# A change to a kernel

A Trainium2 kernel in Tile. Each change is traced through the code before it is run; then its result is given, and at the end why.

## The inputs

From the reference program:

~~~python
D_MODEL = 1024
BATCH = 1
SEQ = 512
DEPTH = 1
HEAD_DIM = 64
NSA_HEADS = 8
NSA_KV_GROUPS = 2
NSA_REP = NSA_HEADS // NSA_KV_GROUPS
SB_HEADS = 8
CMP_BLOCK = 32
CMP_STRIDE = 16
CMP_HIDDEN = 2 * HEAD_DIM
SEL_BLOCK = 64
SEL_TOPK = 8
WINDOW = 512
Q_BLOCK = 128
SEL_Q_CHUNK = 64
D_FF = -(-8 * D_MODEL // (3 * 256)) * 256
RMS_EPS = 1e-6
NEG_INF = -1e30
FORCE_PRIORITY = 1e4
ATTN_SCALE = 1.0 / math.sqrt(HEAD_DIM)
NSA_Q_DIM = NSA_HEADS * HEAD_DIM
NSA_KV_DIM = 6 * NSA_KV_GROUPS * HEAD_DIM
NSA_GATE_DIM = 3 * NSA_HEADS
SB_QKV_DIM = 3 * SB_HEADS * HEAD_DIM
MERGE_DIM = 2 * D_MODEL
D_IN = NSA_Q_DIM + NSA_KV_DIM + NSA_GATE_DIM + SB_QKV_DIM + MERGE_DIM
IN_SPLITS = (NSA_Q_DIM, NSA_Q_DIM + NSA_KV_DIM, NSA_Q_DIM + NSA_KV_DIM + NSA_GATE_DIM,
             NSA_Q_DIM + NSA_KV_DIM + NSA_GATE_DIM + SB_QKV_DIM)
PLE_DIM = 256
EPS = 1e-6
GM_WIDTH = 512
GM_GROUPS = 8
GM_CHUNK = 128
HG_HEADS = 4
HG_KEY = 128
HG_VAL = 128
HG_CHUNK = 64
HG_KW = HG_HEADS * HG_KEY
def setup_inputs(seed=0):
    out = dict(first_inputs(seed))
    for name, value in second_inputs(seed + 1).items():
        if name != "x":
            out[name + "_2"] = value
    return out
def setup_inputs(seed=0):
    import zlib
    import numpy as np
    out = dict(_drawn_inputs(seed))
    spreads = {}
    factors = {'cmp_pos_k': 53.061,
     'cmp_pos_v': 7.907,
     'gm_ln_g_2': 23.106,
     'gm_ln_b_2': 41.564,
     'hg_lb_param_2': 21.746,
     'g_ple_2': 6.163}
    for name, (base, spread) in spreads.items():
        noise = np.random.default_rng([zlib.crc32(name.encode()), seed]).standard_normal(out[name].shape)
        drawn = base * np.exp(spread * noise) if base else spread * noise
        out[name] = __import__('jax').numpy.asarray(drawn.astype(out[name].dtype))
    for name, factor in factors.items():
        out[name] = (out[name] * factor).astype(out[name].dtype)
    return out
~~~

## The kernel

This version passes the check below. Parts that the changes do not touch are left out, as marked.

~~~python
import itertools
from contextlib import ExitStack
import numpy as np
import concourse.bass as bass
import concourse.bacc as bacc
import concourse.tile as tile
from concourse import mybir
from concourse.bass_utils import run_bass_kernel_spmd
F32 = mybir.dt.float32
F32R = mybir.dt.float32r
BF16 = mybir.dt.bfloat16
I32 = mybir.dt.int32
# ... lines 13 to 16 left out
P = 128
S = 512
D = 1024
KT = D // P
HD = 64
NCMP = 31
DFF = 2816
FT = DFF // P
FH = FT // 2
EPS = 1e-6
NE = 32
SLOTS = 64
BIG = 1e32
RING = 1024
FULL = slice(0, S)
HALVES = (slice(0, S // 2), slice(S // 2, S))
LNEXP = "natural_log_exp_and_others"
SIGM = "sigmoid_and_others"
SILU = "silu_and_others"
GELU = "gelu_apprx_tanh_and_others"
COLS = ["c", "g_mix", "g_ffn", "g_fin", "b_ada", "g_mix2", "g_ffn2", "g_ple", "g_fin2", "lb"]
# ... lines 38 to 46 stand in the diff
    i = np.arange(P)
    a = np.zeros((P, NCST), np.float32)
    def put(n, v):
        a[:, KO[n]:KO[n] + v.shape[1]] = v
    put("ident", np.eye(P))
    put("negones", -np.ones((P, P)))
    d = 384 + i[:, None] - np.arange(512)[None, :]
    put("dist", np.where(d >= 0, -d, -BIG))
    t = np.arange(4)[None, :, None] * P + i[:, None, None]
    e = np.arange(NCMP)[None, None, :] * 16 + 31
    put("cdist", np.where(t - e >= 0, e - t, -BIG).reshape(P, -1))
# ... lines 58 to 63 stand in the diff
def _cols(v):
    return np.ascontiguousarray(v.reshape(-1, P).T)
def _tiles(w, c=P):
    k, m = w.shape
    return np.ascontiguousarray(w.reshape(k // P, P, m // c, c).transpose(2, 1, 0, 3))
def _halves(w):
    m = w.shape[1]
    return np.ascontiguousarray(w.reshape(2, 4, P, m // 256, 256).transpose(3, 0, 2, 1, 4))
def _layout(a):
    o = {}
    o["cst"], o["tri"] = _constants()
    o["x"] = np.ascontiguousarray(a["x"][0].T.reshape(KT, P, S).transpose(1, 0, 2))
    o["cols"] = np.concatenate([
        _cols(a["c"][0]), _cols(a["norm_mix_g"][0]), _cols(a["norm_ffn_g"][0]), _cols(a["norm_final_g"]),
        _cols(a["b_ada"][0]), _cols(a["g_mix_2"][0]), _cols(a["g_ffn_2"][0]), _cols(a["g_ple_2"][0]),
        _cols(a["g_final_2"]), _cols(a["hg_lb_param_2"].reshape(-1))], axis=1)
    o["w_ada"] = _halves(a["w_ada"][0])
    w = a["w_in"][0]
    q, kv, gate, sb, merge = (w[:, s:e] for s, e in ((0, 512), (512, 1280), (1280, 1304), (1304, 2840), (2840, 4888)))
    q = q.reshape(D, 2, 4, HD).transpose(0, 2, 1, 3).reshape(D, 512)
    o["w_in"] = _tiles(np.concatenate([kv[:, 0:256], kv[:, 256:384], kv[:, 512:640], q, sb[:, :1024]], axis=1))
    o["w_vg"] = np.concatenate([kv[:, 384:512], kv[:, 640:768], gate], axis=1).reshape(KT, P, 280).transpose(1, 0, 2)
    o["w_v"] = _halves(sb[:, 1024:])
    o["w_merge"] = _tiles(merge)
    o["cmp_w1"] = np.stack([a["cmp_w1_k"][0].reshape(2, 8, P, P).transpose(0, 2, 1, 3),
                            a["cmp_w1_v"][0].reshape(2, 8, P, P).transpose(0, 2, 1, 3)])
    o["cmp_pos"] = np.concatenate([a["cmp_pos_k"][0].reshape(16, P).T, a["cmp_pos_v"][0].reshape(16, P).T], axis=1)
    o["cmp_w2"] = np.concatenate([a["cmp_w2_k"][0], a["cmp_w2_k"][0], a["cmp_w2_v"][0]], axis=1)
    pa = a["w_proj_a"][0].reshape(2, 4, HD, D).transpose(1, 0, 2, 3).reshape(512, D)
    o["w_proj"] = np.concatenate([_tiles(pa), _tiles(a["w_proj_b"][0])], axis=2)
# ... lines 94 to 100 left out
    o["w_in2"] = _tiles(np.concatenate([hf, hq, u], axis=1))
    o["w_v2"] = np.ascontiguousarray(np.concatenate([hi, og, v], axis=1).reshape(4, 2, P, 3, 512).transpose(3, 0, 2, 1, 4))
    o["w_merge2"] = _tiles(gg)
    o["rows"] = np.stack([a["gm_ln_g_2"][0], a["gm_ln_b_2"][0], a["hg_norm_g_2"][0]])
    o["w_sp"] = a["gm_w_sp_2"][0].transpose(2, 0, 1)
    o["b_sp"] = a["gm_b_sp_2"][0].reshape(4, 2, P).transpose(1, 0, 2)
    o["w_proj2"] = np.concatenate([_tiles(a["w_up_a_2"][0]), _tiles(a["w_up_b_2"][0])], axis=2)
    o["w_out2"] = _tiles(a["w_out_2"][0])
    wr = np.concatenate([a["w_grp_2"][0], a["w_exp_2"][0]], axis=1)
    o["w_route"] = wr.reshape(KT, P, 36).transpose(1, 0, 2)
    o["w1"] = a["w1_2"][0].reshape(NE, 2, 4, P, 512).transpose(0, 1, 3, 2, 4)
    o["w3"] = a["w3_2"][0].reshape(NE, 2, 4, P, 512).transpose(0, 1, 3, 2, 4)
    o["w2"] = a["w2_2"][0].reshape(NE, 2, 2, P, D).transpose(0, 1, 3, 2, 4)
# ... lines 114 to 116 left out
    return {k: np.ascontiguousarray(v) for k, v in o.items()}
class _InOrder:
    def __init__(self, tc, eng):
        self.tc, self.eng, self.last = tc, eng, None
        self.order = mybir.DependencyInfo(mybir.DependencyClass.NoSync, mybir.DependencyReason.DATA)
    def _put(self, i):
        if self.last:
            self.tc.add_manual_dep(i.ins, self.last, self.order)
        self.last = i.ins.name
    def matmul(self, *a, **k):
        self._put(self.eng.matmul(*a, **k))
    def transpose(self, *a, **k):
        self._put(self.eng.transpose(*a, **k))
class _Cat:
    def __init__(self, tiles):
        self.tiles = tiles
    def __getitem__(self, i):
        return self.tiles[i[1] // 4][:, i[1] % 4]
def build(tc, A, out, probe=None, stop=None):
# ... lines 136 to 138 left out
def _build(ctx, tc, nc, A, out, probe, stop):
    banks = None
    V, SC, G, T = nc.vector, nc.scalar, nc.gpsimd, nc.tensor
    const = ctx.enter_context(tc.tile_pool(name="const", bufs=1))
    ring = ctx.enter_context(tc.tile_pool(name="ring", bufs=1))
    acts = ctx.enter_context(tc.tile_pool(name="acts", bufs=1))
    small = ctx.enter_context(tc.tile_pool(name="small", bufs=1))
    ps = ctx.enter_context(tc.tile_pool(name="ps", bufs=1, space=PSUM))
    cst = const.tile([P, NKEPT], F32, name="cst")
# ... lines 148 to 151 left out
    G.memset(ones, 1.0)
    eps = const.tile([P, 1], F32, name="eps")
    G.memset(eps, EPS)
    epsq = const.tile([P, 1], F32, name="epsq")
    G.memset(epsq, EPS * EPS)
    def K(n):
        t, o = (cst, KO[n]) if KO[n] < NKEPT else (csta, KO[n] - NKEPT)
        return t[:, o:o + CSTN[CSTS.index(n)]]
    def C(n, i=0, w=1):
        return cols[:, CO[n] + i:CO[n] + i + w]
    ident = K("ident")
    def mm_ps(name="mm"):
        return ps.tile([P, S], F32, tag="mm", bufs=2, name=name)
    def s_ps(name="sps"):
        return ps.tile([P, S], F32, tag="s", bufs=3, name=name)
    def z_ps(name="zps"):
        return ps.tile([P, S], F32, tag="z", bufs=2, name=name)
    def o_ps(name="ops"):
        return ps.tile([P, S], F32, tag="o", bufs=1, name=name)
    wide = itertools.cycle([mm_ps, mm_ps, z_ps, z_ps])
    narrow = itertools.cycle([mm_ps])
    banks = wide
    group, gate = [], []
    order = mybir.DependencyInfo(mybir.DependencyClass.NoSync, mybir.DependencyReason.DATA)
    def table(name):
        i = SC.preload_act_table_set(name)
        for a in group:
            tc.add_manual_dep(i.ins, a, order)
        group.clear()
        gate[:] = [i.ins.name]
    def act(*a, **k):
        i = SC.activation(*a, **k)
        if gate:
            tc.add_manual_dep(i.ins, gate[0], order)
            group.append(i.ins.name)
    def tmp(name="tmp"):
        return small.tile([P, S], F32, tag="tmp", bufs=4, name=name)
    def tmp_r(name):
        return small.tile([P, S], F32R, tag="tmp", bufs=4, name=name)
    def line(name, dt=F32):
        return small.tile([P, S], dt, tag="row", bufs=3, name=name)
    def load(ap, raw=None):
        _, kt, c = ap.shape
        if raw is None:
            raw = ring.tile([P, 1024], F32, tag="raw", bufs=3, name="raw")
        r = raw[:, :kt * c].rearrange("p (k c) -> p k c", k=kt)
        nc.sync.dma_start(r, ap)
        return r
    def loadw(ap):
        return split(load(ap))
    def split_to(h, l, src, copy=SC.copy, sub=V.tensor_sub):
        last_split[:] = copy(h, src).ins, sub(l, src, h.bitcast(F32)).ins
    last_split = []
    def split(r, copy=SC.copy, sub=V.tensor_sub, pool=ring, bufs=3):
        _, kt, c = r.shape
        w = [pool.tile([P, 1024], F32R, tag=t_, bufs=bufs, name=t_)[:, :kt * c].rearrange("p (k c) -> p k c", k=kt)
             for t_ in ("wh", "wl")]
        split_to(*w, r, copy, sub)
        return w
    def mm3(pt, ah, al, bh, bl, first, last):
        T.matmul(pt, ah, bh, start=first, stop=False)
        T.matmul(pt, ah, bl, start=False, stop=False)
        T.matmul(pt, al, bh, start=False, stop=last)
    def fm_first(ws, x, parts=(FULL,)):
        pts = [b("fm") for b, _ in zip((mm_ps, mm_ps, z_ps), ws)]
        tiles = list(zip(ws, pts))
        for cs in parts:
# ... lines 219 to 223 left out
        return pts
    def fm(w, x, k0=0, kt=KT, cs=FULL):
        (wh, wl), (xh, xl) = w, x
        pt = next(banks)("fm")[:, :cs.stop - cs.start]
        for k in range(kt):
            mm3(pt, wh[:, k0 + k], wl[:, k0 + k], xh[:, k][:, cs], xl[:, k][:, cs], k == 0, k == kt - 1)
        return pt
    def fm_last(w, x, kt, done, after, m0=0, n=3):
        for m in range(m0, KT - n):
            done(m, fm(loadw(w(m)), x, 0, kt), FULL)
        ws = [loadw(w(m)) for m in range(KT - n, KT)]
        for cs in HALVES:
            for m in range(KT - n, KT):
                done(m, fm(ws[m - KT + n], x, 0, kt, cs), cs)
# ... lines 238 to 257 left out
    def pair(w, x, c):
# ... lines 259 to 261 left out
        s1, s2 = (sum_w()[:, :2 * n * P].rearrange("p (k c) -> p k c", c=P) for _ in range(2))
        G.tensor_add(s1[:, :n], r2[:, :n], r2[:, n:])
        G.tensor_sub(s1[:, n:], s1[:, :n], r1[:, :n])
        G.tensor_sub(s2[:, :n], r1[:, :n], r2[:, :n])
        G.tensor_sub(s2[:, n:], r1[:, n:], s1[:, n:])
        b1, b2 = (split_sum(t_) for t_ in (s1, s2))
        a2 = split_w22(r2[:, n:])
        def mul(pt, wt, k0, b, first=True):
            for k in range(n):
                xh, xl = b(k)
                for i, (a_, b_) in enumerate(((wt[0], xh), (wt[0], xl), (wt[1], xh))):
                    T.matmul(pt, a_[:, k0 + k], b_, start=(first and k + i == 0), stop=(k == n - 1 and i == 2),
                             skip_group_check=True)
        u = tmp("u")
        p1, p6 = mm_ps("p1")[:, t1], z_ps("p6")[:, t1]
        p5, p7, p3 = (s_ps(n_)[:, t1] for n_ in ("p5", "p7", "p3"))
# ... lines 278 to 280 left out
        SC.copy(u[:, t1], p1)
# ... lines 282 to 325 left out
        p = mul(z_ps("p3"), split(r12), x.part(1, 1))
        V.tensor_add(c12, u4, p)
    def tm(ws, x, done):
# ... lines 329 to 331 left out
        for some in ((0,), (1,), (2, 3)):
            pts = [next(banks)("tm")[:, :rows[0][0].shape[1]] for _ in some]
# ... lines 334 to 340 left out
    def step(it, n=1):
        for _ in range(n):
            next(it, None)
    def sq_add(acc, ap, first, scale=1.0, eng=V):
# ... lines 345 to 352 left out
    def rstd(acc, cs=FULL, r=None, bias=eps):
        pt = s_ps("ss")[:, cs]
# ... lines 355 to 359 left out
    def hilo(pool, name, kt, c=S, **kw):
# ... lines 361 to 364 left out
    def split_act(dst, k, src, cs=FULL, eng=V):
        SC.copy(dst[0][:, k][:, cs], src)
        eng.tensor_sub(dst[1][:, k][:, cs], src, dst[0][:, k][:, cs].bitcast(F32))
    def normed(h, r, gain, shift, cs, ks=range(KT), q=None):
# ... lines 369 to 383 left out
    silb = small.tile([P, KT, 32], F32, tag="tmp", bufs=4, name="silb")
# ... lines 385 to 392 left out
        pt = s_ps("adaps")
# ... lines 394 to 415 left out
        pt = s_ps("adaps")
# ... lines 417 to 440 left out
    with tc.tile_pool(name="firstw", bufs=1) as firstw:
        with tc.tile_pool(name="first", bufs=1) as first:
# ... lines 443 to 468 left out
    mix = phase.enter_context(tc.tile_pool(name="mix", bufs=1))
# ... lines 470 to 473 left out
    work = workp.enter_context(tc.tile_pool(name="work", bufs=2))
# ... lines 475 to 499 left out
    negones = work.tile([P, P], F32R, bufs=1, name="negones")
    V.tensor_copy(negones, K("negones"))
# ... lines 502 to 507 left out
    for i in range(2):
        pt = fms[i]
        raw = tmp("kc")
# ... lines 511 to 525 left out
    def compress(i):
        pt = z_ps("cps")
# ... lines 528 to 548 left out
        pt = s_ps("ctr")
        T.transpose(pt[:, :62], gel, ident[:62, :62])
        gt = work.tile([P, 62], F32, tag="gelt", bufs=1, name="gelt")
        V.tensor_copy(gt, pt[:, :62])
        for g in range(2):
            pt = s_ps("cps2")
            gs = gt[:, g * NCMP:g * NCMP + NCMP]
# ... lines 556 to 573 left out
    def proj_vsw():
        w = [loadw(A["w_vg"][:, k:min(k + 3, KT)]) for k in range(0, KT, 3)]
        def done(t, pt):
            V.tensor_copy(vsw[:, t], pt[:, :256])
            act(gates[:, t], pt[:, 256:], AF.Exp, scale=-1.0)
# ... lines 579 to 594 left out
        V.tensor_tensor(sc.rearrange("p t n -> p (t n)"), pc[:, :4 * NCMP], K("cdist"), ALU.add)
        V.reduce_max(mx, sc, axis=AX.X)
        V.tensor_tensor(sc, sc, mx.unsqueeze(2).to_broadcast([P, 4, NCMP]), ALU.subtract)
        act(sc, sc, AF.Exp, scale=2.0 ** -(head + 1))
        V.reduce_sum(sm, sc, axis=AX.X)
        V.reciprocal(sm, sm)
        V.tensor_tensor(sm, sm, gates[:, :, head * 3], ALU.mult)
        V.tensor_tensor(sm[:, 0:1], sm[:, 0:1], K("rowok"), ALU.mult)
# ... lines 603 to 605 left out
        pt = s_ps("ptr")
# ... lines 607 to 611 left out
    def softmax_tok(j, g, b):
# ... lines 613 to 616 left out
        pr = []
# ... lines 618 to 623 left out
            V.tensor_tensor_reduce(out=p, in0=pt[:, :n], in1=K("dist")[:, S - n:], scale=1.0, scalar=-3e38,
                                   op0=ALU.add, op1=ALU.max, accum_out=mx[:, t:t + 1])
# ... lines 626 to 655 left out
    def nsas():
        todo, po, pts = [], None, {}
# ... lines 658 to 682 left out
            ps_[g] = work.tile([P, 384], F32, tag="sum", name="sum")
# ... lines 684 to 727 left out
        for i, _ in enumerate(f(j)):
# ... lines 729 to 749 left out
        for _ in it:
# ... lines 751 to 757 left out
    mix = phase.enter_context(tc.tile_pool(name="mixb", bufs=1))
    nslot = 6
    def slot(name, dt=F32):
        return mix.tile([P, 4, S], dt, tag="slot", bufs=nslot, name=name)
# ... lines 762 to 770 left out
    def merge_out(wm, wp, branches, yf, y, early=()):
        for m in range(KT):
            ada_next(2)
            gs = []
# ... lines 775 to 785 left out
        ts_ = [mix.tile([P, 4, S], F32R, tag="slot", bufs=nslot, name="y") for _ in range(4)]
# ... lines 787 to 794 left out
    def done(m, pt, cs):
        V.scalar_tensor_tensor(X[:, m, cs], pt, mod[:, 16 + m:17 + m], X[:, m, cs], ALU.mult, ALU.add)
        sq_add(acc[:, cs], X[:, m, cs], m == 0)
# ... lines 798 to 829 left out
    def done(m, pt, cs):
        V.scalar_tensor_tensor(X[:, m, cs], pt, mod[:, 40 + m:41 + m], X[:, m, cs], ALU.mult, ALU.add)
        q = acc[:, cs] if m == 0 else tmp("sq")[:, cs]
        SC.activation(q, X[:, m, cs], AF.Square)
        if m == 0:
            V.tensor_scalar(acc2[:, cs], q, geps[:, m:m + 1], None, ALU.mult)
        else:
            V.scalar_tensor_tensor(acc2[:, cs], q, geps[:, m:m + 1], acc2[:, cs], ALU.mult, ALU.add)
            G.tensor_add(acc[:, cs], acc[:, cs], q)
# ... lines 839 to 842 left out
    def down(m, pt, k0, kn, w=None, cs=FULL):
        wh, wl = loadw(A["w_down"][m][:, k0:k0 + kn]) if w is None else w
# ... lines 845 to 849 left out
    for m in range(KT):
        if m < KT - 2:
            pt = next(banks)("fm")
            for k0, kn in ((0, 8), (8, 8), (16, 6)):
                down(m, pt, k0, kn)
            done(m, pt, FULL)
    pts = [next(banks)("fm") for _ in range(2)]
    for i in range(2):
        for k0 in (0, 8):
            down(KT - 2 + i, pts[i], k0, 8)
    ws = [loadw(A["w_down"][KT - 2 + i][:, 16:22]) for i in range(2)]
    for cs in HALVES:
        for i in range(2):
            down(KT - 2 + i, pts[i], 16, 6, ws[i], cs)
            done(KT - 2 + i, pts[i][:, cs], cs)
# ... lines 865 to 868 left out
    rout = phase.enter_context(tc.tile_pool(name="rout", bufs=1))
    mix = phase.enter_context(tc.tile_pool(name="mix2", bufs=1))
    ns, na = 8, 3
    def slot(name, dt=F32, tag="slot"):
        return mix.tile([P, 4, S], dt, tag=tag, bufs={"slot": ns, "aux": na}[tag], name=name)
    def aux(name, dt=F32):
        return slot(name, dt, "aux")
    bounds = const.tile([P, 64], F32, name="bounds")
    G.memset(bounds, float(np.finfo(np.float32).max))
    for i in range(2):
        b_ = bounds[64 * i:64 * i + 64]
        G.affine_select(out=b_, in_=b_, pattern=[[1, 64]], compare_op=ALU.is_ge, fill=0.0, base=0,
                        channel_multiplier=-1)
    scanm = line("scanm").rearrange("p (a b) -> p a b", a=8)
    G.memset(scanm, 1.0)
    G.memset(scanm[:, :, 0:1], 0.0)
    bsp = line("bsp").rearrange("p (j t) -> p j t", j=4)
    for i in range(2):
        nc.sync.dma_start(bsp[64 * i:64 * i + 64], A["b_sp"][i:i + 1].to_broadcast([64, 4, P]))
    lbs = mix.tile([P, 4, 4], F32, name="lbs")
    l0, l1, mxl = C("lb", 0, 4), C("lb", 4, 4), lbs[:, 3]
    V.tensor_tensor(mxl, l0, l1, ALU.max)
    V.tensor_tensor(lbs[:, 0], l0, mxl, ALU.subtract)
    V.tensor_tensor(lbs[:, 1], l1, mxl, ALU.subtract)
    act(lbs[:, 0:2], lbs[:, 0:2], AF.Exp)
    V.tensor_tensor(lbs[:, 2], lbs[:, 0], lbs[:, 1], ALU.add)
    V.reciprocal(lbs[:, 2], lbs[:, 2])
    V.tensor_tensor(lbs[:, 0], lbs[:, 0], lbs[:, 2], ALU.mult)
    V.tensor_scalar(lbs[:, 1], lbs[:, 0], -1.0, 1.0, ALU.mult, ALU.add)
    qd, ki, kt_, iv = slot("qd"), slot("ki"), slot("ke"), slot("iv")
    dec = mix.tile([P, 4, 8], F32, name="dec")
    table(SIGM)
    fms = fm_first([loadw(A["w_in2"][hh]) for hh in range(3)], h, HALVES)
    for hh in range(4):
        act(ki[:, hh], fms[hh] if hh < 3 else fm(loadw(A["w_in2"][hh]), h), AF.Sigmoid)
    table(SILU)
    for hh in range(4):
        act(qd[:, hh], fm(loadw(A["w_in2"][4 + hh]), h), AF.Silu)
    def tm_proj(n, dst, copy):
        pts = [next(banks)("tm") for _ in range(4)]
        for i in range(4):
            wh, wl = loadw(A["w_v2"][n, i])
            for t in range(4):
                ts = slice(t * P, t * P + P)
                for k in range(2):
                    mm3(pts[t], h[0][:, 2 * i + k, ts], h[1][:, 2 * i + k, ts], wh[:, k], wl[:, k],
                        i + k == 0, i + k == 4)
        for t in range(4):
            copy(dst[:, t], pts[t])
    tm_proj(0, iv, SC.copy)
    table(LNEXP)
    ho = slot("ho")
    for h0 in (0, 2):
# ... lines 922 to 924 left out
        lf, b_ = (mix.tile([P, 2, S], F32, tag="x4", bufs=2, name=n_) for n_ in ("lf", "b"))
        act(lf, f, AF.Ln)
        SC.activation(f, f, AF.Copy, scale=-1.0, bias=1.0)
        for i in range(2):
            V.tensor_tensor_scan(b_[:, i], scanm.rearrange("p a b -> p (a b)"), lf[:, i], 0.0, ALU.mult, ALU.add)
        act(lf, b_, AF.Exp)
        b3, e3, l3 = (t_.rearrange("p h (a b) -> p (h a) b", a=8) for t_ in (b_, e2, lf))
        V.tensor_tensor(e3, b3[:, :, 63:64].to_broadcast([P, 16, 64]), b3, ALU.subtract)
# ... lines 933 to 938 left out
    for hh in range(4):
        pt = s_ps("ketr")
        for t in range(4):
            T.transpose(pt[:, t * P:t * P + P], ho[:, hh, t * P:t * P + P], ident)
        SC.copy(kt_[:, :, hh * P:hh * P + P], pt.rearrange("p (t k) -> p t k", t=4))
    rs = small.tile([P, 16], F32, tag="rs", name="rs")
    state = None
    for t in range(4):
        pa = s_ps("att")
        for c in range(2):
            cp = slice(c * 64, c * 64 + 64)
            cs = slice(t * P + c * 64, t * P + c * 64 + 64)
            for hh in range(4):
                T.matmul(pa[cp, hh * 64:hh * 64 + 64], ki[:, hh, cs], qd[:, hh, cs], start=True, stop=True)
        at = mix.tile([P, 4, P], F32, tag="x2", bufs=3, name="at")[:, :, :64]
        bound = bounds.unsqueeze(1).to_broadcast([P, 4, 64])
        V.tensor_tensor(at, pa[:, :256].rearrange("p (h t) -> p h t", h=4), bound, ALU.min)
        V.scalar_tensor_tensor(at, bound, -1.0, at, ALU.mult, ALU.max)
        po = o_ps("ho")
        for c in range(2):
            cp = slice(c * 64, c * 64 + 64)
            cs = slice(t * P + c * 64, t * P + c * 64 + 64)
            n = 2 * t + c
            for hh in range(4):
                hs = slice(hh * P, hh * P + P)
# ... lines 964 to 966 left out
            if n < 7:
                pd = z_ps("ds")
                for hh in range(4):
                    hs = slice(hh * P, hh * P + P)
                    T.matmul(pd[:, hs], kt_[cp, t, hs], iv[cp, t, hs], start=True, stop=True)
                new = mix.tile([P, 4, P], F32, tag="x2", bufs=3, name="state")
                for hh in range(4):
                    hs = slice(hh * P, hh * P + P)
                    if state is None:
                        V.tensor_copy(new[:, hh], pd[:, hs])
                    else:
                        V.scalar_tensor_tensor(new[:, hh], state[:, hh], dec[:, hh, n:n + 1], pd[:, hs],
                                               ALU.mult, ALU.add)
                state = new
        SC.copy(ho[:, t], po)
        o2 = tmp("o2")
        V.tensor_tensor(o2, ho[:, t], ho[:, t], ALU.mult)
        V.reduce_sum(rs[:, 4 * t:4 * t + 4], o2.rearrange("p (h v) -> p h v", h=4), axis=AX.X)
    vn = slot("vn")
    tm_proj(2, vn, SC.copy)
    u = slot("u")
    for i in range(4):
        SC.copy(u[:, i], fm(loadw(A["w_in2"][8 + i]), h))
    og = slot("og")
    tm_proj(1, og, SC.copy)
    for k in range(KT):
        V.scalar_tensor_tensor(X[:, k], X[:, k], C("g_fin", k), r, ALU.mult, ALU.mult)
    hgn = line("hgn")
    nc.sync.dma_start(hgn, A["rows"][2:3].to_broadcast([P, 512]))
    rows = mix.tile([P, 2, 512], F32, tag="x4", bufs=2, name="rows")
    nc.sync.dma_start(rows, A["rows"][0:2].unsqueeze(0).to_broadcast([P, 2, 512]))
    wsp = mix.tile([P, 8, P], F32, tag="x4", bufs=2, name="wsp")
    nc.sync.dma_start(wsp, A["w_sp"])
    G.affine_select(out=wsp, in_=wsp, pattern=[[0, 8], [1, P]], compare_op=ALU.is_ge, fill=0.0, base=0,
                    channel_multiplier=-1)
    ga, gb = ([slot("gates") for _ in range(2)] for _ in range(2))
    def merge_gates():
        for m in range(KT):
            for i, g_ in enumerate((ga, gb)):
                SC.copy(g_[m // 4][:, m % 4], fm(loadw(A["w_merge2"][8 * i + m]), h))
            yield
    more = merge_gates()
    st = small.tile([P, 3, 4], F32, tag="st", name="st")
    table(GELU)
    for t in range(4):
        act(vn[:, t], vn[:, t], AF.Gelu_apprx_tanh, accum_out=st[:, 0, t:t + 1])
    for i in range(4):
        act(u[:, i], u[:, i], AF.Gelu_apprx_tanh)
    V.tensor_scalar(st[:, 0], st[:, 0], -1.0 / 512, None, ALU.mult)
    for t in range(4):
        q2 = tmp("q2")
        SC.activation(q2, vn[:, t], AF.Square, bias=st[:, 0, t:t + 1], accum_out=st[:, 1, t:t + 1])
    table(LNEXP)
    act(st[:, 1], st[:, 1], AF.Ln, scale=1.0 / 512, bias=eps)
    act(st[:, 1], st[:, 1], AF.Exp, scale=-0.5)
# ... lines 1022 to 1024 left out
    step(more, 2)
    for t in range(4):
        V.tensor_scalar(vn[:, t], vn[:, t], st[:, 0, t:t + 1], st[:, 1, t:t + 1], ALU.add, ALU.mult)
        V.tensor_tensor(vn[:, t], vn[:, t], rows[:, 0], ALU.mult)
        V.tensor_tensor(vn[:, t], vn[:, t], rows[:, 1], ALU.add)
    for j in range(4):
        pt = s_ps("sg")
# ... lines 1032 to 1036 left out
        ys = tmp("ys")
        V.tensor_tensor(ys.rearrange("p (c t) -> p c t", c=4), pt.rearrange("p (c t) -> p c t", c=4),
                        bsp[:, j:j + 1].to_broadcast([P, 4, P]), ALU.add)
        V.tensor_tensor(u[:, j], ys, u[:, j], ALU.mult)
    step(more, 2)
    for t in range(4):
        act(og[:, t], og[:, t], AF.Sigmoid)
        G.tensor_tensor(og[:, t], og[:, t], hgn, ALU.mult)
        o2 = ho[:, t].rearrange("p (h v) -> p h v", h=4)
        V.tensor_tensor(o2, o2, rs[:, 4 * t:4 * t + 4].unsqueeze(2).to_broadcast([P, 4, P]), ALU.mult)
        V.tensor_tensor(ho[:, t], ho[:, t], og[:, t], ALU.mult)
        step(more)
        pt = s_ps("ytr")
        for hh in range(4):
            T.transpose(pt[:, hh * P:hh * P + P], ho[:, t, hh * P:hh * P + P], ident)
        p4 = pt.rearrange("p (h t) -> p h t", h=4)
        ts = slice(t * P, t * P + P)
        SC.copy(vn[:, :, ts], p4)
    for _ in more:
        pass
    y = hilo(acts, "h", KT)
    for k in range(KT):
        split_act(y, k, (u, vn)[k // 4][:, k % 4])
    ya, yb = ([t_[:, 4 * i:4 * i + 4] for t_ in y] for i in range(2))
    probe("yah", ya[0])
    probe("ybh", yb[0])
    acc = sq_acc()
    ht = []
# ... lines 1065 to 1070 stand in the diff
        V.tensor_tensor(X[:, m], pt, X[:, m], ALU.add)
        sq_add(acc, X[:, m], m == 0)
        hf = tmp("hf")
        V.tensor_scalar(hf, X[:, m], C("g_ffn2", m), None, ALU.mult)
        T.matmul(pl[:36], wr[:, m], hf, start=(m == 0), stop=(m == KT - 1))
        pt = s_ps("htr")
        for t in range(4):
            T.transpose(pt[:, t * P:t * P + P], hf[:, t * P:t * P + P], ident)
# ... lines 1079 to 1085 stand in the diff
    for m in range(KT):
        w = loadw(A["w_proj2"][m])
        gs = [g_[m // 4][:, m % 4] for g_ in (ga, gb)]
        for i, b in enumerate((ya, yb)):
# ... lines 1090 to 1116 stand in the diff
        f = rt(name + "f")
        V.reduce_max(m, v, axis=AX.X)
        V.tensor_tensor(oh, v, m.unsqueeze(2).to_broadcast([P, 4, n]), ALU.is_equal)
        V.tensor_tensor(oh, oh, K("riota")[:, 0:n].unsqueeze(1).to_broadcast([P, 4, n]), ALU.mult)
        V.reduce_max(f, oh, axis=AX.X)
        V.tensor_tensor(oh, oh, f.unsqueeze(2).to_broadcast([P, 4, n]), ALU.is_equal)
# ... lines 1123 to 1144 stand in the diff
    for t in range(4):
        T.matmul(pr[:, 4 * NE:5 * NE], onesb, Mb[:, t], start=(t == 0), stop=(t == 3))
# ... lines 1147 to 1154 stand in the diff
    V.reduce_sum(pg, gd, axis=AX.X)
    V.reciprocal(pg, pg)
    V.tensor_tensor(m2, m2, m1, ALU.subtract)
    V.tensor_tensor(m2, m2, rT, ALU.mult)
    act(m2, m2, AF.Exp)
    V.tensor_scalar(m1, m2, 1.0, None, ALU.add)
    V.reciprocal(m1, m1)
    V.tensor_tensor(m1, m1, pg, ALU.mult)
    V.tensor_tensor(m2, m2, m1, ALU.mult)
# ... lines 1164 to 1172 stand in the diff
    cnti = rout.tile([P, NE + 1], I32, name="cnti")
# ... lines 1174 to 1182 stand in the diff
            for n, f, q in (("w1", 0, p), ("w1", 1, p), ("w3", 0, p), ("w3", 1, p), ("w2", 0, p - 1), ("w2", 1, p - 1)):
# ... lines 1184 to 1192 stand in the diff
        nc.sync.dma_start(w, ap)
        return [w[:, k] for k in range(kt)]
    def ring_tile(tag):
        return ring.tile([P, 1024], F32, tag=tag, bufs=3, name="mw")
    blocks = expert_blocks()
    aps = [next(blocks) for _ in range(17)]
    ahead = [None] * 17
    w = x8(4, 512)
    nc.sync.dma_start(w, aps[2])
    ahead[2] = [w[:, k] for k in range(4)]
    ahead[3] = half_load(mix.tile([P, 1024], F32, tag="x4", bufs=2, name="mw"), aps[3][:, 0:2])
    for n in (0, 1, 4, 5):
        ahead[n] = expert_load(aps[n])
# ... lines 1206 to 1211 stand in the diff
    def expert_w():
        return ahead.pop(0) if ahead else expert_load(next(blocks))
# ... lines 1214 to 1235 stand in the diff
            po = (o_ps, s_ps)[m % 2]("comb")
            parts = [(y_, pairs[p]["dt"]) for p in ps_ for y_ in pairs[p]["y"]]
            for s, (y_, dt) in enumerate(parts):
                T.matmul(po, y_[:, m // 4, (m % 4) * P:(m % 4) * P + P], dt, start=(s == 0),
                         stop=(s == len(parts) - 1))
            V.tensor_tensor(X[:, m], po, X[:, m], ALU.add)
            if fin:
# ... lines 1243 to 1269 stand in the diff
        for n in range(2):
            pt = (mm_ps, z_ps)[q_]("h")
            for f in range(2):
                ws = [expert_w(), expert_w()]
                for k in range(4):
                    for i in range(2):
                        ss = slice((2 * q_ + i) * SLOTS, (2 * q_ + i) * SLOTS + SLOTS)
                        T.matmul(pt[i * 64:i * 64 + 64], xg[:, 4 * f + k, ss], ws[i][k],
                                 start=(f + k == 0), stop=(f + k == 4))
            if n == 0:
                act(hs, pt, AF.Silu, scale=st["gt"][:, 1:2])
            else:
                V.scalar_tensor_tensor(hs, pt, st["gt"][:, 0:1], hs, ALU.mult, ALU.mult)
        st["hs"] = hs
    def hidden_turned(p):
        st = pairs[p]
        pt = s_ps("hidt")
        for k in range(4):
            T.transpose(pt[:, k * P:k * P + P], st["hs"][:, k * P:k * P + P], ident)
        st["hT"] = tmp("hT")
        V.tensor_copy(st["hT"], pt)
    def outputs(p):
        st = pairs[p]
        ys = [(mm_ps, z_ps)[p % 2]("y") for _ in range(2)]
        for f in range(2):
            ws = [expert_w(), expert_w()]
            for k in range(2):
                for n in range(2):
                    for i in range(2):
                        c0 = (2 * f + k) * P + i * 64
                        T.matmul(ys[n][i * 64:i * 64 + 64], st["hT"][:, c0:c0 + 64], ws[i][k][:, n * S:n * S + S],
                                 start=(f + k == 0), stop=(f + k == 2))
        if p < NP - 1:
            yh, yl = pair_tile("y")
        else:
            w = expert_tile(dt=F32R)
            yh, yl = w[:, 0:2], w[:, 2:4]
        st["y"] = yh, yl
        for n in range(2):
            SC.copy(yh[:, n], ys[n])
            V.tensor_tensor(yl[:, n], ys[n], yh[:, n].bitcast(F32), ALU.subtract)
    ple = []
    def ple_loads():
        return [load(a) for a in (A["p"], A["w_ple"][0], A["w_ple"][1])]
    def ple_proj(raws):
        def split_slot(r):
            _, kt, c = r.shape
            t_ = expert_tile(2, 1024, F32R)
            w = [t_[:, i, :kt * c].rearrange("p (k c) -> p k c", k=kt) for i in range(2)]
            split_to(*w, r)
            return w
        pf, *ws = [split_slot(r) for r in raws]
        for t_ in (x8(4, S), expert_tile(4, S)):
            ple.extend(t_[:, i] for i in range(4))
# ... lines 1324 to 1334 stand in the diff
        if p % 2 == 0:
            nxt = gather(p // 2 + 1, sts[p // 2 + 1]) if p < NP - 2 else ple_proj(raws) if p < NP else iter(())
        if p == NP - 4:
            raws = ple_loads()
        if p < NP:
            hidden(p)
        if p > 0:
# ... lines 1342 to 1349 stand in the diff
        turned(p)
        if p + 1 < NP:
            gates_of(p + 1)
    T = nc.tensor
    banks = wide
    def big(n, dt=F32):
        ts_ = [expert_tile(dt=dt) for _ in range(n)]
        return _Cat(ts_)
    def last(h, acc, xo, ws):
        fms = fm_first(ws, h)
        r = rstd(acc)
        acc, r_out = sq_acc(), line("rstd")
        def done(m, pt, cs):
            sg = tmp("psg")[:, cs]
            V.tensor_tensor(sg, pt, r[:, cs], ALU.mult)
            act(sg, sg, AF.Sigmoid)
            V.tensor_tensor(sg, sg, ple[m][:, cs], ALU.mult)
            V.tensor_tensor(xo[:, m][:, cs], X[:, m, cs], sg, ALU.add)
            sq_add(acc[:, cs], xo[:, m][:, cs], m == 0)
# ... lines 1369 to 1379 left out
            table(SIGM)
        for m, pt in enumerate(fms):
            done(m, pt, FULL)
        fm_last(lambda m: A["w_pg"][m], h, KT, done, after, 2, 3)
    ws = [split(load(A["w_pg"][m]), sub=G.tensor_sub) for m in range(2)]
    acc = sq_acc()
    hb = [big(KT // 4, F32R), big(KT // 4, F32R)]
    x6 = big(KT // 4)
    def fin(m):
        split_scaled(hb, m, X[:, m], C("g_ple", m))
        sq_add(acc, X[:, m], m == 0, eng=G)
    table(LNEXP)
    for _ in combine((NP - 2, NP - 1), fin):
        pass
    probe("x5", X)
    last(hb, acc, x6, ws)
    dram = ctx.enter_context(tc.tile_pool(name="dram", bufs=1, space=bass.MemoryType.DRAM))
    most = nc.values_load(cnti[0:1, NE:NE + 1], min_val=0, max_val=S)
# ... lines 1398 to 1404 stand in the diff
        ovt = tmp("ovt")
        V.tensor_copy(ovt[:NE], pt[:NE])
        ovd = dram.tile([NE, S], F32, name="ovd")
        nc.sync.dma_start(ovd, ovt[:NE])
        xa = []
        for n, tag, bufs in ((4, "x8", 2), (2, "x4", 2), (1, "x2", 3)):
            t_ = x8(n, S) if n == 4 else mix.tile([P, n, S], F32, tag=tag, bufs=bufs, name="xa")
            xa += [t_[:, i] for i in range(n)]
        xa.append(line("xa"))
        for k in range(KT):
            fs = slice(k * P, k * P + P)
            pt = [s_ps("xh"), s_ps("xl")]
            for s in range(2):
                for t in range(4):
                    T.transpose(pt[s][:, t * P:t * P + P], ht[s][:, t, fs].bitcast(F32), ident)
            SC.copy(xa[k], pt[0])
            V.tensor_tensor(xa[k], pt[1], xa[k], ALU.add)
        pt = s_ps("rrow")
        rd = tmp("rd")
        for t in range(4):
            V.tensor_scalar(rd[:, t * P:t * P + P], ident, rT[:, t:t + 1], None, ALU.mult)
        T.matmul(pt, ones, rd, start=True, stop=True)
        for k in range(KT):
            V.tensor_tensor(xa[k], pt, xa[k], ALU.mult)
        with tc.For_i(0, NE, 1) as e:
            ce = nc.values_load(cnti[0:1, bass.ds(e, 1)], min_val=0, max_val=S)
            with tc.If(ce > SLOTS):
                row = tmp("row")
                nc.sync.dma_start(row, ovd[bass.ds(e, 1)].to_broadcast([P, S]))
                def dyn(n):
                    ws = []
                    for f in range(2):
                        ap = A[n][bass.ds(e, 1), f:f + 1].rearrange("o i p k c -> p (o i k) c")
                        w = expert_tile(*ap.shape[1:])
                        nc.sync.dma_start(w, ap)
                        ws.append(w)
                    return ws
                wa, wb = dyn("w1"), dyn("w3")
                hid = [ring.tile([P, 1024], F32, tag="raw", bufs=3, name="ohid") for _ in range(2)]
                hid = [hid[f // 2][:, (f % 2) * S:(f % 2) * S + S] for f in range(4)]
                for f in range(4):
                    fs = slice(f * P, f * P + P)
                    pa, pb = mm_ps("oa"), mm_ps("ob")
                    for w, pt in ((wa, pa), (wb, pb)):
                        for k in range(KT):
                            T.matmul(pt, w[k // 4][:, k % 4, fs], xa[k], start=(k == 0),
                                     stop=(k == KT - 1))
                    sg = tmp("osg")
# ... lines 1453 to 1455 left out
                for m in range(KT):
# ... lines 1457 to 1459 left out
                    yt = tmp("oyt")
                    V.tensor_tensor(yt, py, row, ALU.mult)
                    V.tensor_tensor(X[:, m], X[:, m], yt, ALU.add)
# ... lines 1463 to 1468 left out
        last(hb, acc, X, [loadw(A["w_pg"][m]) for m in range(2)])
    phase.close()
def kernel(**inputs):
    lay = _layout({k: np.asarray(v) for k, v in inputs.items()})
    nc = bacc.Bacc("TRN2", target_bir_lowering=False, num_devices=1, dynamic_dma_scratch_size=RING)
    A = {n: nc.dram_tensor(f"in_{n}", a.shape, mybir.dt.from_np(a.dtype), kind="ExternalInput").ap()
# ... lines 1475 to 1479 left out
    o = np.asarray(r.results[0]["out"])
    return np.ascontiguousarray(o.transpose(1, 0, 2).reshape(D, S).T)[None]
~~~

## The check

Each version is built for the chip and then run in the instruction-level simulator with its race detector on. The run must end, and the outputs must be finite and agree with the reference within bounds. A version can fail by a data race, a semaphore race, a deadlock, NaN or inf, wrong values, a read of memory that it has not written, or a refusal by the build. The simulator fills memory that was never written with NaN and refuses most reads of bytes that still belong to an earlier tile. Tile gives a tile its slot at its first write; tiles of one tag take their slots in the order in which the code first writes them, while other ready work may be reordered; a deadlock over slots is found when the kernel is built.

## Change 1, to the kernel above

~~~diff
--- before.py
+++ after.py
@@ -38,9 +38,9 @@
 COLN = [8, 8, 8, 8, 48, 8, 8, 8, 8, 8]
 CO = dict(zip(COLS, np.cumsum([0] + COLN[:-1]).tolist()))
 NCOL = sum(COLN)
-CSTS = ["ident", "iota", "riota", "negones", "dist", "cdist", "rowok", "qscale"]
-CSTN = [128, 64, 8, 128, 512, 4 * NCMP, 1, 4]
-NKEPT = sum(CSTN[:3])
+CSTS = ["ident", "iota", "riota", "icol", "negones", "dist", "cdist", "rowok", "qscale"]
+CSTN = [128, 64, 8, 1, 128, 512, 4 * NCMP, 1, 4]
+NKEPT = sum(CSTN[:4])
 KO = dict(zip(CSTS, np.cumsum([0] + CSTN[:-1]).tolist()))
 NCST = sum(CSTN)
 def _constants():
@@ -58,6 +58,7 @@
     put("qscale", 0.125 * 2.0 ** (np.arange(4)[None, :] + 1 + 4 * (i[:, None] // 64)))
     put("rowok", (i[:, None] >= 31).astype(np.float32))
     put("iota", np.tile(np.arange(64), (P, 1)))
+    put("icol", i[:, None] % 64)
     put("riota", np.tile(8.0 - np.arange(8), (P, 1)))
     upper = i[:, None] < i[None, :]
     return a, np.concatenate([upper - 1.0, np.where(upper, 0.0, -1e30), upper], axis=1).astype(np.float32)
@@ -1065,6 +1066,7 @@
     wr = mix.tile([P, KT, 36], F32, tag="x2", bufs=3, name="wr")
     nc.sync.dma_start(wr, A["w_route"])
     pl = o_ps("logits")
+    subs = []
     def done(m, pt):
         if m == 0:
             ht.extend(t_.rearrange("p (t a) s -> p t (a s)", t=4) for t_ in hilo(acts, "h", KT))
@@ -1079,7 +1081,7 @@
         p3 = pt.rearrange("p (t f) -> p t f", t=4)
         fs = slice(m * P, m * P + P)
         SC.copy(ht[0][:, :, fs], p3)
-        V.tensor_tensor(ht[1][:, :, fs], p3, ht[0][:, :, fs].bitcast(F32), ALU.subtract)
+        subs.append(V.tensor_tensor(ht[1][:, :, fs], p3, ht[0][:, :, fs].bitcast(F32), ALU.subtract))
     for g_ in (*ga, *gb):
         act(g_, g_, AF.Sigmoid)
     y = _Cat([slot("yh", F32R) for _ in range(2)]), _Cat([slot("yl", F32R) for _ in range(2)])
@@ -1090,27 +1092,40 @@
             V.tensor_tensor(gs[i], fm(w, b, 4 * i, 4), gs[i], ALU.mult)
         G.tensor_add(gs[0], gs[0], gs[1])
         split_act(y, m, gs[0])
-    for m in range(KT):
-        done(m, fm(loadw(A["w_out2"][m]), y))
+    T = _InOrder(tc, nc.tensor)
+    pts = [fm(loadw(A["w_out2"][0]), y)]
+    for m in range(1, KT):
+        pts.append(fm(loadw(A["w_out2"][m]), y))
+        done(m - 1, pts[m - 1])
+    done(KT - 1, pts[KT - 1])
     probe("x4", X)
     if stop == "b2":
         return
     table(LNEXP)
     def rt(name, *shape):
         return rout.tile([P, 4, *shape], F32, name=name)
+    lfm = tmp("lfm")
+    SC.copy(lfm[:36], pl[:36])
+    pt = s_ps("ltr")
+    for t in range(4):
+        T.transpose(pt[:, t * 36:t * 36 + 36], lfm[:36, t * P:t * P + P], ident[:36, :36])
+    rtmp = tmp("rtmp")
+    used = [0]
+    def rv(*shape):
+        n = 4 * int(np.prod(shape))
+        v = rtmp[:, used[0]:used[0] + n]
+        used[0] += n
+        if len(shape) == 1:
+            return v.rearrange("p (t a) -> p t a", t=4)
+        return v.rearrange("p (t a b) -> p t a b", t=4, a=shape[0])
+    L = rv(36)
+    V.tensor_copy(L, pt[:, :144].rearrange("p (t e) -> p t e", t=4))
     rT = rt("rT")
     pt = s_ps("ssT")
     for t in range(4):
         T.matmul(pt[:, t:t + 1], acc[:, t * P:t * P + P], ones[:, 0:1], start=True, stop=True)
     act(rT, pt[:, 0:4], AF.Ln, scale=1.0 / D, bias=eps)
     act(rT, rT, AF.Exp, scale=-0.5)
-    lfm = tmp("lfm")
-    SC.copy(lfm[:36], pl[:36])
-    pt = s_ps("ltr")
-    for t in range(4):
-        T.transpose(pt[:, t * 36:t * 36 + 36], lfm[:36, t * P:t * P + P], ident[:36, :36])
-    L = tmp("L")[:, :144].rearrange("p (t e) -> p t e", t=4)
-    V.tensor_copy(L, pt[:, :144].rearrange("p (t e) -> p t e", t=4))
     def first_max(name, v, n):
         m = rt(name + "m")
         oh = rt(name + "oh", n)
@@ -1123,22 +1138,22 @@
         return m, oh
     gl = L[:, :, 0:4]
     gm, goh = first_max("g", gl, 4)
-    gsel = rt("gsel", 4, 8)
+    gsel = rv(4, 8)
     V.tensor_tensor(gsel, L[:, :, 4:36].rearrange("p t (g e) -> p t g e", g=4),
                     goh.unsqueeze(3).to_broadcast([P, 4, 4, 8]), ALU.mult)
-    sel = rt("sel", 8)
+    sel = rv(8)
     V.reduce_sum(sel, gsel.rearrange("p t g e -> p t e g"), axis=AX.X)
     m1, oh1 = first_max("e1", sel, 8)
     V.scalar_tensor_tensor(sel, oh1, -3e38, sel, ALU.mult, ALU.add)
     m2, oh2 = first_max("e2", sel, 8)
-    oh12 = rt("oh12", 8)
+    oh12 = rv(8)
     V.tensor_tensor(oh12, oh1, oh2, ALU.add)
     def outer(dst, oh):
         V.tensor_tensor(dst.rearrange("p t (g e) -> p t g e", g=4), goh.unsqueeze(3).to_broadcast([P, 4, 4, 8]),
                         oh.unsqueeze(2).to_broadcast([P, 4, 4, 8]), ALU.mult)
     Mb = rout.tile([P, 4, NE], BF16, name="Mb")
     outer(Mb, oh12)
-    pr = s_ps("rank")
+    pr = o_ps("rank")
     for t in range(4):
         for t2 in range(t + 1):
             T.matmul(pr[:, t * NE:t * NE + NE], triub if t2 == t else onesb, Mb[:, t2], start=(t2 == 0), stop=(t2 == t))
@@ -1147,8 +1162,16 @@
     rk = rt("rk", NE)
     V.tensor_scalar(rk, Mb, -1000.0, 1000.0, ALU.mult, ALU.add)
     V.tensor_tensor(rk, rk, pr[:, :4 * NE].rearrange("p (t e) -> p t e", t=4), ALU.add)
+    def slots_at(dst, e0, ne):
+        return V.tensor_tensor(dst, rk[:, :, e0:e0 + ne].unsqueeze(3).to_broadcast([P, 4, ne, SLOTS]),
+                               K("iota").unsqueeze(1).unsqueeze(1).to_broadcast([P, 4, ne, SLOTS]), ALU.is_equal)
+    def onehot():
+        return mix.tile([P, 4, 4, SLOTS], F32R, tag="x4", bufs=2, name="dh")
+    dh0 = onehot()
+    i = slots_at(dh0[:, :, 0:2], 0, 2)
+    tc.add_manual_dep(subs[-1].ins, i.ins.name, order)
     pg = rt("pg")
-    gd = rt("gd", 4)
+    gd = rv(4)
     V.tensor_tensor(gd, gl, gm.unsqueeze(2).to_broadcast([P, 4, 4]), ALU.subtract)
     V.tensor_tensor(gd, gd, rT.unsqueeze(2).to_broadcast([P, 4, 4]), ALU.mult)
     act(gd, gd, AF.Exp)
@@ -1164,9 +1187,14 @@
     V.tensor_tensor(oh1, oh1, m1.unsqueeze(2).to_broadcast([P, 4, 8]), ALU.mult)
     V.tensor_tensor(oh2, oh2, m2.unsqueeze(2).to_broadcast([P, 4, 8]), ALU.mult)
     V.tensor_tensor(oh1, oh1, oh2, ALU.add)
-    GM = rt("GM", NE + 1)
-    outer(GM[:, :, 0:NE], oh1)
-    V.tensor_copy(GM[:, :, NE], rT)
+    gm_ = rv(NE + 1)
+    outer(gm_[:, :, 0:NE], oh1)
+    V.tensor_copy(gm_[:, :, NE], rT)
+    GM = rout.tile([P, 4, 2 * (NE + 1)], F32R, name="GM")
+    V.tensor_copy(GM[:, :, :NE + 1], gm_)
+    V.tensor_tensor(GM[:, :, NE + 1:], gm_, GM[:, :, :NE + 1].bitcast(F32), ALU.subtract)
+    V.tensor_tensor(dh0[:, :, 2:4], rk[:, :, 2:4].unsqueeze(3).to_broadcast([P, 4, 2, SLOTS]),
+                    K("iota").unsqueeze(1).unsqueeze(1).to_broadcast([P, 4, 2, SLOTS]), ALU.is_equal)
     cnt = rout.tile([P, NE + 1], F32, name="cnt")
     V.tensor_copy(cnt[:, :NE], pr[:, 4 * NE:5 * NE])
     V.reduce_max(cnt[:, NE:], cnt[:, :NE], axis=AX.X)
@@ -1174,9 +1202,13 @@
     V.tensor_copy(cnti, cnt)
     table(SILU)
     NG = NE // 4
-    slot_tags = itertools.cycle(4 * ["slot"] + na * ["aux"] + (ns - 4) * ["slot"])
+    slot_tags = itertools.cycle(4 * ["slot"] + na * ["aux"] + (ns - 4) * ["slot"] + ["raw"])
+    ring_free = [True]
+    def next_tag(weights=False):
+        t_ = next(slot_tags)
+        return t_ if t_ != "raw" or (weights and ring_free[0]) else next(slot_tags)
     def expert_tile(kt=4, c=512, dt=F32):
-        return slot("mw", dt, next(slot_tags)).rearrange("p a b -> p (a b)").rearrange("p (k c) -> p k c", k=kt)
+        return slot("mw", dt, next_tag()).rearrange("p a b -> p (a b)").rearrange("p (k c) -> p k c", k=kt)
     NP = NE // 2
     def expert_blocks():
         for p in range(NP + 1):
@@ -1184,9 +1216,12 @@
                 if 0 <= q < NP:
                     yield from (A[n][2 * q + i, f] for i in range(2))
     def expert_load(ap):
-        w = expert_tile(*ap.shape[1:])
+        tag, kt = next_tag(True), ap.shape[1]
+        if tag == "raw":
+            return [w for i in range(2) for w in half_load(ring_tile(tag), ap[:, i * kt // 2:(i + 1) * kt // 2])]
+        w = slot("mw", F32, tag).rearrange("p a b -> p (a b)").rearrange("p (k c) -> p k c", k=kt)
         nc.sync.dma_start(w, ap)
-        return [w[:, k] for k in range(ap.shape[1])]
+        return [w[:, k] for k in range(kt)]
     def half_load(tile_, ap):
         _, kt, c = ap.shape
         w = tile_.rearrange("p (k c) -> p k c", k=kt)
@@ -1206,6 +1241,7 @@
     ahead[3] += half_load(ring_tile("raw"), aps[3][:, 2:4])
     for n in range(6, 13):
         ahead[n] = expert_load(aps[n])
+    next(slot_tags)
     for n, tags in zip(range(13, 17), (("raw", "raw"), ("wh", "wl"), ("wh", "wl"), ("wh", "wl"))):
         half = aps[n].shape[1] // 2
         ahead[n] = [w for k in range(2) for w in half_load(ring_tile(tags[k]), aps[n][:, k * half:k * half + half])]
@@ -1214,22 +1250,27 @@
     def pair_tile(name):
         return [ring.tile([P, 1024], F32R, tag=t_, bufs=3, name=name + t_).rearrange("p (k s) -> p k s", k=2)
                 for t_ in ("wh", "wl")]
-    def gather(g, st):
-        dh = mix.tile([P, 4, 4, SLOTS], F32R, tag="x4", bufs=2, name="dh")
-        V.tensor_tensor(dh, rk[:, :, 4 * g:4 * g + 4].unsqueeze(3).to_broadcast([P, 4, 4, SLOTS]),
-                        K("iota").unsqueeze(1).unsqueeze(1).to_broadcast([P, 4, 4, SLOTS]), ALU.is_equal)
+    def gather(g, st, parts=(slice(0, 4 * SLOTS),)):
+        if g == 0:
+            dh = dh0
+        else:
+            dh = onehot()
+            slots_at(dh, 4 * g, 4)
         xg = x8(KT, 4 * SLOTS)
         st["dh"], st["xg"] = dh, xg
-        for k in range(0, KT, 2):
-            pt = s_ps("gath")
-            for i in range(2):
-                fs = slice((k + i) * P, (k + i) * P + P)
-                for t in range(4):
-                    for s in range(2):
-                        T.matmul(pt[:, i * 256:i * 256 + 256], ht[s][:, t, fs], dh[:, t].rearrange("p e s -> p (e s)"),
-                                 start=(t + s == 0), stop=(t + s == 4))
-                if i == 1:
-                    SC.copy(xg[:, k:k + 2].rearrange("p k s -> p (k s)"), pt)
+        for cs in parts:
+            for k in range(0, KT, 2):
+                pt = s_ps("gath")
+                n = cs.stop - cs.start
+                for i in range(2):
+                    fs = slice((k + i) * P, (k + i) * P + P)
+                    for t in range(4):
+                        for s in range(2):
+                            T.matmul(pt[:, i * n:i * n + n], ht[s][:, t, fs],
+                                     dh[:, t].rearrange("p e s -> p (e s)")[:, cs],
+                                     start=(t + s == 0), stop=(t + s == 4))
+                    if i == 1:
+                        SC.copy(xg[:, k:k + 2, cs], pt[:, :2 * n].rearrange("p (k s) -> p k s", k=2))
                 yield
     def combine(ps_, fin=None):
         for m in range(KT):
@@ -1243,27 +1284,35 @@
                 fin(m)
             yield
     pairs = [{} for _ in range(NP)]
-    def slots_of(p):
-        q_ = p % 2
-        return sts[p // 2]["dh"][:, :, 2 * q_:2 * q_ + 2].bitcast(F32)
     def gates_of(p):
-        dq = slots_of(p)
+        dq = sts[p // 2]["dh"][:, :, 2 * (p % 2):2 * (p % 2) + 2]
+        n = NE + 1
         pgt = s_ps("gate")
         for t in range(4):
-            T.matmul(pgt[:, 0:NE + 1], dq[:, t].rearrange("p e s -> p (e s)"), GM[:, t],
+            T.matmul(pgt[:, 0:2 * n], dq[:, t].rearrange("p e s -> p (e s)"), GM[:, t],
                      start=(t == 0), stop=(t == 3))
+        gs = mix.tile([P, n], F32, tag="gs", bufs=1, name="gs")
+        SC.copy(gs, pgt[:, 0:n])
+        V.tensor_tensor(gs, pgt[:, n:2 * n], gs, ALU.add)
         gt = pairs[p]["gt"] = mix.tile([P, 2], F32, tag="gt", bufs=2, name="gt")
-        V.tensor_copy(gt[:, 1:2], pgt[:, NE:NE + 1])
+        V.tensor_copy(gt[:, 1:2], gs[:, NE:n])
         for i in range(2):
             hs_ = slice(i * 64, i * 64 + 64)
-            V.tensor_tensor(gt[hs_, 0:1], pgt[hs_, 2 * p + i:2 * p + i + 1], gt[hs_, 1:2], ALU.mult)
+            V.tensor_tensor(gt[hs_, 0:1], gs[hs_, 2 * p + i:2 * p + i + 1], gs[hs_, NE:n], ALU.mult)
+    rkT = line("rkT", F32R)
+    def ranks_turned():
+        pt = s_ps("rkT")
+        for t in range(4):
+            T.transpose(pt[:NE, t * P:t * P + P], rk[:, t], ident)
+        V.tensor_copy(rkT[:NE], pt[:NE])
     def turned(p):
-        dq = slots_of(p)
         pt = s_ps("dtr")
-        for t in range(4):
-            T.transpose(pt[:, t * P:t * P + P], dq[:, t].rearrange("p e s -> p (e s)"), ident)
+        of = tmp_r("of")[:NE, :P]
+        G.tensor_copy(of.rearrange("p (e s) -> p e s", e=2),
+                      ident[:NE, 2 * p:2 * p + 2].unsqueeze(2).to_broadcast([NE, 2, SLOTS]))
+        T.matmul(pt, of, rkT[:NE], start=True, stop=True)
         pairs[p]["dt"] = mix.tile([P, S], F32R, tag="x2", bufs=3, name="dt")
-        V.tensor_copy(pairs[p]["dt"], pt)
+        V.tensor_scalar(pairs[p]["dt"], pt, K("icol"), None, ALU.is_equal)
     def hidden(p):
         st, xg, q_ = pairs[p], sts[p // 2]["xg"], p % 2
         hs = tmp("hs")
@@ -1324,11 +1373,10 @@
         for m in range(KT):
             SC.copy(ple[m], fm(ws[m // 4], pf, 2 * (m % 4), 2))
             yield
-    T = _InOrder(tc, nc.tensor)
     sts = [{} for _ in range(NG + 1)]
     banks = itertools.cycle([s_ps])
-    for _ in gather(0, sts[0]):
-        pass
+    first = gather(0, sts[0], (slice(0, 2 * SLOTS), slice(2 * SLOTS, 4 * SLOTS)))
+    step(first, KT // 2)
     gates_of(0)
     comb = nxt = iter(())
     for p in range(NP + 1):
@@ -1342,8 +1390,13 @@
             outputs(p - 1)
         if p == NP:
             break
+        if p == NP - 6:
+            ring_free[0] = False
+        if p == 0:
+            step(first, KT // 2)
+            ranks_turned()
         hidden_turned(p)
-        step(nxt, KT // 2)
+        step(nxt, KT // (2 if p >= NP - 2 else 4))
         if p % 2 == 0 and p > 0:
             comb = combine((p - 2, p - 1))
         step(comb, KT // 2)
@@ -1398,7 +1451,9 @@
     with tc.If(most > SLOTS):
         ov = rt("ovg", NE)
         V.tensor_scalar(ov, rk, float(SLOTS), None, ALU.is_ge)
-        V.tensor_tensor(ov, ov, GM[:, :, 0:NE], ALU.mult)
+        gf = tmp("gf")[:, :4 * NE].rearrange("p (t e) -> p t e", t=4)
+        V.tensor_tensor(gf, GM[:, :, 0:NE].bitcast(F32), GM[:, :, NE + 1:2 * NE + 1].bitcast(F32), ALU.add)
+        V.tensor_tensor(ov, ov, gf, ALU.mult)
         pt = s_ps("ovt")
         for t in range(4):
             T.transpose(pt[:NE, t * P:t * P + P], ov[:, t], ident)
~~~

### Trace

1. The diff, hunk by hunk.
 - Constants: new column `icol`, `NKEPT` 200 to 201.
 - Output projection: `subs` collects the low-half subtracts, `T = _InOrder` moves earlier, and `fm` of block m is issued before `done(m - 1)`.
 - Router: `lfm`/`ltr` move before `ssT`, scratch is carved from `rtmp`, and `rank` moves from tag "s" to tag "o".
 - `dh0` (tag "x4") is written early in two parts, with a manual edge from `subs[-1]`.
 - `GM` becomes an F32R hi/lo pair of 66 columns.
 - Expert weights: a "raw" entry joins the tag cycle, guarded by `ring_free`.
 - `gather` works in parts, `gates_of` uses `gs`, and `turned` is rebuilt from `rkT`, `of` and `icol`.
 - Loop: new step counts. Overflow: `gf`.

2. Constants. The offsets are ident 0, iota 128, riota 192, icol 200. `K` tests 200 < 201, so `cst` serves it, and `put("icol", i[:, None] % 64)` has shape [128,1]. `negones` starts at 201, which is offset 0 of `csta`. The `csta` size is on left-out lines. `cst` grows from 800 to 804 bytes, at most one 32-byte pad unit. Nothing collides.

3. Projection pipeline. Does two `pts` in flight run out of banks? Trip m=1 issues fm(1), then done(0). Trip m=2 needs one more bank, and `pts[0]` has been read by done(0). Even two banks suffice, and the wide cycle has four. With `_InOrder`, TensorE runs fm(m), the logits matmul m-1, then the transposes m-1. `hf` of m-1 depends only on `pts[m-1]`, which is earlier in the queue. After the loop comes `done(KT - 1, ...)`. No circular wait.

4. The manual edge. `tc.add_manual_dep(i.ins, self.last, order)` in `_InOrder` makes the first argument follow the second. So `tc.add_manual_dep(subs[-1].ins, i.ins.name, order)` makes the earlier subtract of m=7 follow the later one-hot. Does that one-hot need anything the subtract releases?
 - Tag "s" has 3 slots, and htr5, htr6 and htr7 may hold them. `ltr` takes htr5's slot and `ssT` takes htr6's, and both are freed by subtracts 5 and 6. A third new "s" tile before `i` could not have htr7's slot, which the held subtract keeps, but could take the one that `ltr` frees once `V.tensor_copy(L, ...)` has read it. The third was `pr = s_ps("rank")`, and it is now `o_ps("rank")`. The "o" slot held `pl`, released by `SC.copy(lfm[:36], pl[:36])`. The next "s" tiles are in `gather`, after `i`.
 - `tmp` has 4 slots. `lfm` and `rtmp` replace tiles read by TensorE or by squares; the subtract reads no tmp.
 - `dh0` takes an "x4" slot, whose earlier holders `rows` and `wsp` were last read before the merge.
 The chain to `rk` never reads `ht`. The edge points forward in trace order, but scheduling is done at context exit over a graph, and this graph has no cycle. Both ends are on VectorE, so NoSync suffices.

5. `rtmp` columns: L 144, gsel to 272, sel to 304, oh12 to 336, gd to 352, gm_ 132 more to 484, within 512. Each view is written whole before it is read: `gm_` by `outer` for 0:32 and by the copy for column 32. The views are disjoint, and rtmp stays one live tile.

6. `GM` is [P,4,66]: hi in 0:33, lo in 33:66. `gates_of` multiplies the F32R `dq` (exact 0 or 1) by both, so each slot picks one token. `gs` = hi + lo with one PSUM operand, which obeys the PSUM page of the Trainium skill: a VectorE instruction takes at most one tensor input from PSUM. Column NE is rT and 2p+i is the gate, as before. In the overflow block, `GM[:, :, NE + 1:2 * NE + 1]` is 33:65, the 32 low halves. Correct.

7. `dh0` parts. `slots_at` writes experts 0:2 and the later instruction writes 2:4. `gates_of(0)` reads 0:2. `step(first, 4)` does slots 0..127, all four k pairs. `hidden(0)` reads ss 0:64 and 64:128. The second `step(first, 4)` comes after `hidden(0)` and before `hidden(1)`. In a part, n=128 and pt columns 0:256 map to `xg[:, k:k+2, cs]`. The i=0 group is finished before i=1 starts in the same bank, so cleared written-bits do no harm.

8. Gather steps. Later gathers yield 4 times. At p=0, 2 steps create `dh` and k=0,2; at p=1, 2 steps do k=4,6, before hidden(2). gates_of(2) at the end of p=1 finds `dh`. Middle p=6,7: the same. p=12,13 finish gather(7). At p=14,15 the count is 4+4=8, matching the eight `ple` yields. "x4": ahead[3]'s half is consumed in hidden(0) before gather(1) writes its one-hot, and dh(g) is last read at p=2g. "x8": xg(g) is last read by hidden(2g+1), while xg(g+2) starts at p=2g+2. No slot cycle.

9. Raw weights. ahead uses 4+7=11 tags, then `next(slot_tags)` skips the raw entry, so the cycle restarts. A raw load takes 2 of 3 ring tiles: kt=4 gives halves [2,512], kt=2 gives [1,1024], both 1024 columns. The next raw load is 12 cycle entries later. Weights are consumed in load order, so each wait is on an earlier consumer. Does a raw load collide with `ple_loads` holding all three? `ring_free` goes False at p=10 and the loads start at p=12. Closed.

10. `turned`. `rkT[:32]` is written at p=0 by `ranks_turned` before `turned(0)`. `of` rows e pick ident columns 2p, 2p+1, up to 30,31 at p=15. The matmul contracts 32 partitions and gives row m the rank of expert 2p + m//64. Unselected tokens have at least 1000, so F32R rounding cannot bring them to 0..63, and small integers are exact. Equality with m%64 equals the old transpose. GpSimd reads and writes only SBUF here. `of`, hs and hT need three of four tmp slots. `rkT` holds one of three "row" slots until p=15; the later `acc` and `rstd` lines come after the loop.

11. Space. rout loses 832 bytes of scratch and gains 528 for GM; mix gains 132 for `gs`. The later phase shrinks or stays level; the earlier ones grow by at most 32 bytes, and their totals cannot be formed here.

12. Weighing. The riskiest new access is the m=7 subtract held behind the one-hot; with `pr = o_ps("rank")` no third new "s" tile comes before that one-hot. Raw ring sharing is closed by `ring_free`, and the rebuilt `dt` is arithmetically the same. What is left is the builder's handling of a forward edge and the small const growth. The forecast is a pass.

Verdict before the run: it passes the check (chance of passing: 83 in 100).

### Result

The version passed the check. It also gave the right result on a Trainium2 chip.

## Why change 1 passed

A near version deadlocked:

~~~text
DeadlockException: Deadlock detected!
Tile mw_12145 (needed by I-12146, InstDMACopy from kernel.py::1227) is waiting for a slot of tag 'raw' of pool 'ring' (bufs=3); all of that tag's slots are held by raw_12084, raw_12086, raw_12088.
Tile mw_12324 (needed by I-12325, InstDMACopy from kernel.py::1222) is waiting for a slot of tag 'slot' of pool 'mix2' (bufs=8); all of that tag's slots are held by mw_12149, mw_12159, mw_12161, mw_12267, mw_12293, mw_12295, mw_12305, mw_12307.
Tile mw_12441 (needed by I-12442, InstDMACopy from kernel.py::1222) is waiting for a slot of tag 'aux' of pool 'mix2' (bufs=3); all of that tag's slots are held by mw_12269, mw_12279, mw_12281.
[cut]
~~~

From that version to this one:

~~~diff
--- before.py
+++ after.py
@@ -1204,7 +1204,8 @@
     NG = NE // 4
     slot_tags = itertools.cycle(4 * ["slot"] + na * ["aux"] + (ns - 4) * ["slot"] + ["raw"])
-    def next_tag():
+    ring_free = [True]
+    def next_tag(weights=False):
         t_ = next(slot_tags)
-        return t_ if t_ != "raw" else next(slot_tags)
+        return t_ if t_ != "raw" or (weights and ring_free[0]) else next(slot_tags)
     def expert_tile(kt=4, c=512, dt=F32):
         return slot("mw", dt, next_tag()).rearrange("p a b -> p (a b)").rearrange("p (k c) -> p k c", k=kt)
@@ -1216,5 +1217,5 @@
                     yield from (A[n][2 * q + i, f] for i in range(2))
     def expert_load(ap):
-        tag, kt = next(slot_tags), ap.shape[1]
+        tag, kt = next_tag(True), ap.shape[1]
         if tag == "raw":
             return [w for i in range(2) for w in half_load(ring_tile(tag), ap[:, i * kt // 2:(i + 1) * kt // 2])]
@@ -1390,4 +1391,6 @@
         if p == NP:
             break
+        if p == NP - 6:
+            ring_free[0] = False
         if p == 0:
             step(first, KT // 2)
@@ -1449,5 +1452,7 @@
         ov = rt("ovg", NE)
         V.tensor_scalar(ov, rk, float(SLOTS), None, ALU.is_ge)
-        V.tensor_tensor(ov, ov, GM[:, :, 0:NE], ALU.mult)
+        gf = tmp("gf")[:, :4 * NE].rearrange("p (t e) -> p t e", t=4)
+        V.tensor_tensor(gf, GM[:, :, 0:NE].bitcast(F32), GM[:, :, NE + 1:2 * NE + 1].bitcast(F32), ALU.add)
+        V.tensor_tensor(ov, ov, gf, ALU.mult)
         pt = s_ps("ovt")
         for t in range(4):
~~~

The easiest place to break is tag `raw` of pool `ring`, with `bufs=3`. At `p == NP - 4` (12), `ple_loads` takes all three slots. They are freed only when `split_slot` in `ple_proj` reads them, from p=14.

In the near version `expert_load` used `tag, kt = next(slot_tags), ap.shape[1]`, so it could still draw "raw" after p=12. The message shows this: `mw_12145` waits for `raw` while `raw_12084`, `raw_12086` and `raw_12088` hold it. The splits that free them write `expert_tile(2, 1024, F32R)` tiles. By code order these follow the weight tiles of the same tags, and the message shows `slot` and `aux` full of `mw_` tiles. Their matmuls likely stand behind the one needing `mw_12145` in the `_InOrder` TensorE queue. The message cuts off before the whole circle.

Here `if p == NP - 6:` sets `ring_free[0] = False`, and `next_tag(True)` then skips "raw". The flag falls after `hidden(10)` and `outputs(9)`, so every raw weight tile is read by p=10 matmuls, ahead of `ple_loads`. `expert_tile` never takes "raw".

The deciding rule comes from the check's statement on slots and the message: a tag's slots go out in first-write order, and a holder must be released by work not behind the waiter.

The trace in hindsight. The forecast was right. Step 9 decided it: it asked whether a raw load meets `ple_loads` "holding all three" and closed it with `ring_free` False at p=10 and loads at p=12. The recount agrees: 4+7=11 tags used, a cycle of 12, two of three ring tiles per raw load. Step 12 ranked the held m=7 subtract as riskiest, whereas the near run broke in the ring; its doubt about "the builder's handling of a forward edge" is settled by the build. Step 2 rested on the left-out `csta` size and step 11 on totals that cannot be formed; both are settled too. Setting the flag at another p is not run.

To carry over. When a weight stream borrows slots of a tag that another user will later fill completely, find where that user takes its slots and where they are freed, and check that the borrowing stops before the first and that no borrower waits ahead of the second.
